# A change to a kernel

A Trainium2 kernel in raw Bass. Each change is traced through the code before it is run; then its result is given, and at the end why.

## The inputs

From the reference program:

~~~python
D_MODEL = 1024
BATCH = 1
SEQ = 256
DEPTH = 1
NSA_HEADS = 8
NSA_KV_HEADS = 2
NSA_GROUP = NSA_HEADS // NSA_KV_HEADS
NSA_HEAD_DIM = 128
CMP_BLOCK = 32
CMP_STRIDE = 16
CMP_HIDDEN = 256
SEL_BLOCK = 64
SEL_TOPK = 16
WINDOW = 512
NSA_Q_BLOCK = 64
MLA_HEADS = 8
MLA_Q_RANK = 384
MLA_KV_RANK = 256
MLA_NOPE_DIM = 128
MLA_ROPE_DIM = 64
MLA_QK_DIM = MLA_NOPE_DIM + MLA_ROPE_DIM
MLA_V_DIM = 128
MLA_Q_BLOCK = 128
D_FF = 2816
CONV_WIDTH = 3
ROPE_THETA = 10000.0
NORM_EPS = 1e-6
NEG_INF = -1e30
SEL_FORCE = 1e9
W_NSA_Q = NSA_HEADS * NSA_HEAD_DIM
W_NSA_KV = NSA_KV_HEADS * NSA_HEAD_DIM
IN_SPLITS = (W_NSA_Q,
             W_NSA_KV, W_NSA_KV,
             W_NSA_KV, W_NSA_KV,
             W_NSA_KV, W_NSA_KV,
             3 * NSA_HEADS,
             MLA_Q_RANK, MLA_KV_RANK,
             MLA_ROPE_DIM,
             2 * D_MODEL)
IN_WIDTH = sum(IN_SPLITS)
IN_OFFSETS = tuple(int(v) for v in np.cumsum(IN_SPLITS)[:-1])
DEPTH_2 = 2
N_ODD = DEPTH_2 // 2
def setup_inputs(seed=0):
    out = dict(first_inputs(seed))
    for name, value in second_inputs(seed + 1).items():
        if name != "x":
            out[name + "_2"] = value
    return out
def setup_inputs(seed=0):
    import zlib
    import numpy as np
    out = dict(_drawn_inputs(seed))
    spreads = {}
    factors = {'attn_norm': 7.677,
     'nsa_q_norm': 8.0,
     'nsa_kc_norm': 8.0,
     'nsa_ks_norm': 8.0,
     'nsa_kw_norm': 8.0,
     'cmp_k_pe': 3.802,
     'mla_cq_norm': 8.0,
     'mla_ckv_norm': 8.0,
     'mla_q_norm': 8.0,
     'mla_k_norm': 8.0,
     'b_conv': 39.477,
     'b_pw1_2': 52.765,
     'ln_b_2': 121.58,
     'b_pw2_2': 71.248,
     'ffn_norm': 8.0,
     'cmp_v_pe': 2.955,
     'norm_mix_pre_2': 11.499,
     'norm_mix_post_2': 27.969,
     'norm_ffn_pre_2': 13.598,
     'norm_ffn_post_2': 27.461,
     'b_dw_2': 34.159,
     'ln_g_2': 40.904,
     'b_forget_2': 8.0}
    for name, (base, spread) in spreads.items():
        noise = np.random.default_rng([zlib.crc32(name.encode()), seed]).standard_normal(out[name].shape)
        drawn = base * np.exp(spread * noise) if base else spread * noise
        out[name] = __import__('jax').numpy.asarray(drawn.astype(out[name].dtype))
    for name, factor in factors.items():
        out[name] = (out[name] * factor).astype(out[name].dtype)
    return out
~~~

## The kernel

This version passes the check below. Parts that the changes do not touch are left out, as marked.

~~~python
from contextlib import ExitStack
import numpy as np
import concourse.bass as bass
from concourse import mybir
F32 = mybir.dt.float32
F32R = mybir.dt.float32r
ACT = mybir.ActivationFunctionType
ALU = mybir.AluOpType
AX = mybir.AxisListType.X
D, S = 1024, 256
NF = 22
NEG = -1e30
EPS = 1e-6
def _param_table():
    names = [("attn_norm", 8), ("ffn_norm", 8), ("b_ada", 48), ("c", 8), ("nsa_q_norm", 1), ("nsa_kc_norm", 1),
             ("nsa_ks_norm", 1), ("nsa_kw_norm", 1), ("q_sw", 1), ("ks_sw", 1), ("kw_sw", 1),
             ("cmp_k_pe", 32), ("cmp_v_pe", 32), ("mla_cq_norm", 3), ("mla_ckv_norm", 2),
             ("mq_nope", 1), ("mk_nope", 1), ("mq_rope", 1), ("mk_rope", 1), ("mq_rsw", 1), ("mk_rsw", 1),
             ("w_conv", 132), ("b_conv", 44), ("mix_pre", 16), ("mix_post", 16), ("ffn_pre", 16), ("ffn_post", 16),
             ("short", 12), ("b_pw1", 16), ("w_dw", 248), ("b_dw", 8), ("ln_g", 8), ("ln_b", 8), ("b_pw2", 8),
             ("b_forget", 8)]
    at, out = 0, {}
# ... lines 23 to 26 left out
PT_, NPAR = _param_table()
CT_ = {}
NCON = 0
# ... lines 30 to 34 left out
UNITS = {
# ... lines 36 to 44 left out
RAW = {"ada", "ck1", "ck2", "cv1", "cv2"}
class Eng:
    def __init__(self, e, sem):
        self.e, self.sem, self.n, self.seen = e, sem, 0, {}
    def wait(self, *toks):
        for t in toks:
            if t is None:
                continue
            if isinstance(t, list):
                self.wait(*t)
                continue
            sem, v = t
            if self.seen.get(sem.name, 0) < v:
                self.seen[sem.name] = v
                self.e.wait_ge(sem, v)
    def op(self, fn, *after):
        self.wait(*after)
        self.n += 1
        fn(self.e).then_inc(self.sem, 1)
        return (self.sem, self.n)
    def raw(self, fn, *after):
        self.wait(*after)
        fn(self.e)
    def dma(self, fn, sem, n, *after):
        self.wait(*after)
        fn(self.e).then_inc(sem, 16)
        return (sem, 16 * n)
class Bank:
    def __init__(self, t):
        self.t, self.free = t, []
def build(nc, ins, out):
    ctx = ExitStack()
    cnt = [0]
    def sb(shape, dt=F32, c=None, name=None):
        cnt[0] += 1
        return (c or ctx).enter_context(nc.sbuf_tensor(name or f"t{cnt[0]}", shape, dt))
    def sem(n):
        return ctx.enter_context(nc.semaphore(n))
    P, A, V, G, Y = (Eng(e, sem(n)) for e, n in ((nc.tensor, "s_pe"), (nc.scalar, "s_act"), (nc.vector, "s_dve"),
                                                 (nc.gpsimd, "s_pool"), (nc.sync, "s_sp")))
    def now():
        return [(E.sem, E.n) for E in (P, A, V, G)]
# ... lines 87 to 89 left out
    X = sb([128, 8, 256], name="X")
    t_par = Y.dma(lambda e: e.dma_start(par[:], ins["par"]), s_in[0], 1)
    def pc(name, i=0, n=1):
        a = PT_[name][0]
        return par[:, a + i:a + i + n]
    ones = sb([128, 128], name="ones")
    t_ones = V.op(lambda e: e.memset(ones[:], 1.0))
    def cc(name, a=0, b=None):
        o, k = CT_[name]
        return con[:, o + a:o + (k if b is None else b)]
    NR, NS = 5, 2
    rawt = [sb([128, 2048], name=f"raw{i}") for i in range(NR)]
# ... lines 102 to 104 left out
    order = []
    def seq(name, a=0, b=None):
        for i in range(a, len(UNITS[name]) if b is None else b):
            order.append((name, i))
    for i in range(4):
        seq("ada", 4 + i, 5 + i), seq("ada", i, i + 1)
        if i == 1:
            seq("win", 0, 1)
    seq("win", 1, 2)
    for i in range(6):
        seq("win", 2 + i, 3 + i)
        if i % 2:
            seq("ada", 8 + i // 2, 9 + i // 2)
    for n, a in (("ck", 11), ("cv", 13)):
        for i in range(4):
            seq(n + "1", i, i + 1)
            if i % 2:
                seq("ada", a + i // 2, a + i // 2 + 1)
        seq(n + "2")
    for i in range(3):
        seq("win", 10 + i, 11 + i)
        if i:
            seq("ada", 14 + i, 15 + i)
    seq("win", 8, 10)
    seq("wg")
    seq("uq"), seq("ukv")
    for i in range(8):
        seq("win", 13 + i, 14 + i)
        if i < 3:
            seq("ada", 17 + i, 18 + i)
    seq("wo")
    for i in range(22):
        seq("up", i, i + 1)
        if 4 <= i < 8:
            seq("ada", 16 + i, 17 + i)
    seq("down")
    seq("win2"), seq("wf2"), seq("wout2"), seq("f0"), seq("g0")
    seq("pw1"), seq("pw2"), seq("f1"), seq("g1")
    off = {}
    for n, us in UNITS.items():
        o = 0
        for i, (nk, w) in enumerate(us):
            off[(n, i)] = (o, nk, w)
            o += 128 * nk * w
    raw_free = [[] for _ in range(NR)]
# ... lines 150 to 153 left out
    def push_dma():
        i = st["dma"]
        if i >= len(order) or (i >= NR and i - NR not in gone):
            return
        st["dma"] += 1
        o, nk, w = off[order[i]]
        r = i % NR
        src = ins[order[i][0]][o:o + 128 * nk * w].rearrange("(p f) -> p f", p=128)
        t = Y.dma(lambda e: e.dma_start(rawt[r][:, 0:nk * w], src), s_w[r], i // NR + 1, *raw_free[r])
        slots[i] = dict(r=r, nk=nk, w=w, t=t)
    def push_split():
# ... lines 165 to 185 left out
        u.update(s=s, tok=tok)
        gone.add(i)
        push_dma()
        push_dma()
    def take(name, ahead=2):
        i = st["next"]
        st["next"] += 1
        assert order[i][0] == name, (order[i], name)
        while st["split"] < st["dma"] and (
                st["split"] <= i or (st["nsplit"] - st["nrel"] < NS and st["split"] <= i + ahead)):
            push_split()
        u = slots[i]
        u["i"] = i
        return u
    def release(u, tok):
        if "s" in u:
            split_free[u["s"]] = [tok]
            st["nrel"] += 1
        else:
            raw_free[u["r"]] = [tok]
            gone.add(u["i"])
            push_dma()
            push_dma()
# ... lines 209 to 214 left out
    banks = [Bank(ctx.enter_context(nc.psum_tensor(f"ps{i}", [128, 512], F32))) for i in range(8)]
    gb, mb = banks[0:3], banks[3:8]
    rot = {"g": 0, "m": 0}
    def gbank():
        rot["g"] += 1
        return gb[rot["g"] % 3]
    def mbank():
        rot["m"] += 1
        return mb[rot["m"] % 4]
    PR = ((0, 0), (0, 1), (1, 0))
    class Act:
        def __init__(self, nch, c=None):
            self.h, self.l = sb([128, nch, 256], F32R, c), sb([128, nch, 256], F32R, c)
            self.tok = [None] * nch
            self.used = []
        def hl(self):
            return (self.h, self.l)
    def split_act(act, k, src, after, n=1):
        h = A.op(lambda e: e.activation(act.h[:, k:k + n, :], src, ACT.Copy), after, *act.used)
        l = V.op(lambda e: e.tensor_tensor(act.l[:, k:k + n, :], src, act.h[:, k:k + n, :].bitcast(F32), ALU.subtract),
                 h, after, *act.used)
        for j in range(n):
            act.tok[k + j] = [h, l]
        return l
    def mm_fm(u, act, bank, col, first=True, k0=0, start=True, stop=True, last=True):
        P.wait(*bank.free) if first else None
        w, nk = u["w"], u["nk"]
        wt = (hit[u["s"]], lot[u["s"]])
        t = None
        fold = not (start and stop)
        for m in range(2):
            for kt in range(nk):
                P.wait(act.tok[k0 + kt], u["tok"][kt >= u["half"]])
                for j, (a, b) in enumerate(PR):
                    f = kt == 0 and j == 0 and (start and (m == 0 or not fold))
                    z = kt == nk - 1 and j == 2 and stop
                    lhs = wt[a][:, kt * w + col + m * 128:kt * w + col + m * 128 + 128]
                    rhs = act.hl()[b][:, k0 + kt, :]
                    dst = bank.t[:, m * 256:(m + 1) * 256]
                    fn = (lambda e, dst=dst, lhs=lhs, rhs=rhs, f=f, z=z:
                          e.matmul(dst, lhs, rhs, start=f, stop=z, skip_group_check=fold))
                    if m == 1 and kt == nk - 1 and j == 2:
                        t = P.op(fn)
                    else:
                        P.raw(fn)
        return t
    def mm_tm(u, act, bank, col, width):
        P.wait(*bank.free)
        w, nk = u["w"], u["nk"]
        wt = (hit[u["s"]], lot[u["s"]])
        for t in range(2):
            for kt in range(nk):
                P.wait(act.tok[kt], u["tok"][kt >= u["half"]])
                for j, (a, b) in enumerate(PR):
                    lhs = act.hl()[b][:, kt, t * 128:(t + 1) * 128]
# ... lines 270 to 278 left out
    H = Act(8)
    tmpc = ExitStack()
    sqt = [sb([128, 512], name=f"sq{i}") for i in range(2)]
    sq_free = [[], []]
# ... lines 283 to 286 left out
    tm_free = [[] for _ in range(4)]
    def tmp():
        cntr["tmp"] += 1
        i = cntr["tmp"] % 4
        return i, tm[i], tm_free[i]
    def v2(t):
        return t.rearrange("p (k t) -> p k t", t=256)
# ... lines 294 to 297 left out
        def __init__(self, n):
            self.bank, self.n, self.i, self.t = banks[7], n, 0, None
        def add(self, src, after, k=2, square=True):
            if square:
                cntr["sq"] += 1
                s = cntr["sq"] % 2
                sq = v2(sqt[s][:])[:, 0:k, :]
                t = A.op(lambda e: e.activation(sq, src, ACT.Square), after, *sq_free[s])
            else:
                sq, t = src, after
            P.wait(t)
            if self.i == 0:
                P.wait(*self.bank.free)
            for j in range(k):
                f, z = self.i == 0, self.i == self.n - 1
                self.i += 1
                fn = (lambda e, j=j, f=f, z=z: e.matmul(self.bank.t[:, 0:256], ones[:], sq[:, j, :], start=f, stop=z))
                if j == k - 1:
                    self.t = P.op(fn)
                else:
                    P.raw(fn, )
            if square:
                sq_free[s] = [self.t]
            return self.t
    def rstd_from(ps_ap, dim, after, n=256, eps=0):
        cntr["rst"] += 1
        s = cntr["rst"] % 2
        r = rst[s][:, 0:n]
        t1 = A.op(lambda e: e.activation(r, ps_ap, ACT.Ln, bias=epst[:, eps:eps + 1], scale=1.0 / dim),
                  after, t_eps, *rst_free[s])
        t2 = A.op(lambda e: e.activation(r, r, ACT.Exp, scale=-0.5), t1)
        return s, r, t1, t2
    def stat_of(src, src_toks):
        st_ = Stat(8)
        for k in range(0, 8, 2):
            st_.add(src[:, k:k + 2, :], [src_toks[k], src_toks[k + 1]])
        return st_
    def rms_parts(src, src_toks, gain, add, st_):
# ... lines 336 to 338 left out
        def lo(k, i, t, a, h):
            if add is None:
                fn = lambda e: e.tensor_tensor(H.l[:, k, :], t[:, 0:256], H.h[:, k, :].bitcast(F32), ALU.subtract)
            else:
                fn = lambda e: e.scalar_tensor_tensor(out=H.l[:, k, :], in0=t[:, 0:256], scalar=add(k),
                                                      in1=H.h[:, k, :].bitcast(F32), op0=ALU.add, op1=ALU.subtract)
            l = V.op(fn, h, a, *H.used)
            H.tok[k] = [h, l]
            tm_free[i] = [l]
        def chunk(k):
            i, t, fr = tmp()
            a = V.op(lambda e: e.scalar_tensor_tensor(out=t[:, 0:256], in0=src[:, k, :], scalar=gain(k), in1=r,
                                                      op0=ALU.mult, op1=ALU.mult), t2, src_toks[k], g_tok[0], *fr)
            rst_free[s] = [a]
            if add is None:
                h = A.op(lambda e: e.activation(H.h[:, k, :], t[:, 0:256], ACT.Copy), a, *H.used)
            else:
                h = A.op(lambda e: e.activation(H.h[:, k, :], t[:, 0:256], ACT.Identity, bias=add(k)), a, *H.used)
            pend.append((k, i, t, a, h))
            if len(pend) > 2:
                lo(*pend.pop(0))
        def finish():
            while pend:
                lo(*pend.pop(0))
        return chunk, finish
    def rms_h(src, src_toks, gain, add=None, st_=None):
        chunk, finish = rms_parts(src, src_toks, gain, add, st_ or stat_of(src, src_toks))
        for k in range(8):
            chunk(k)
        finish()
    g_tok = [None]
    V.wait(t_par)
    A.wait(t_par)
    x_toks = [t_x] * 8
    cs = sb([128, 8], name="cs")
    mod = sb([128, 48], name="mod")
    gmod = sb([128, 16], name="gmod")
    ce = sb([128, 8], name="ce")
# ... lines 377 to 379 left out
    t_cs = V.op(lambda e: e.tensor_tensor(cs[:], pc("c", 0, 8), ce[:], ALU.mult), a)
    mod_tok = [None] * 48
    later = []
    def flush():
        while later:
            later.pop(0)()
    def ada_on_pe(ui, x):
        u = take("ada", 0)
        r = rawt[u["r"]]
        b = mbank()
        P.wait(*b.free)
        P.wait(u["t"], t_cs)
        for kt in range(8):
            fn = lambda e: e.matmul(b.t[0:1, 0:256], cs[:, kt:kt + 1], r[:, kt * 256:kt * 256 + 256], start=kt == 0,
                                    stop=kt == 7)
            t = P.op(fn) if kt == 7 else P.raw(fn)
        release(u, t)
        c = A.op(lambda e: e.activation(x[0:1, 0:256], b.t[0:1, 0:256], ACT.Copy), t)
        b.free = [c]
        def turn():
            b = mbank()
            P.wait(*b.free)
            P.wait(c)
            P.raw(lambda e: e.matmul(b.t[:, 0:1], x[0:1, 0:128], ones[0:1, 0:1], start=True, stop=True))
            p = P.op(lambda e: e.matmul(b.t[:, 1:2], x[0:1, 128:256], ones[0:1, 0:1], start=True, stop=True))
            e_ = V.op(lambda e: e.tensor_tensor(mod[:, 2 * ui:2 * ui + 2], b.t[:, 0:2], pc("b_ada", 2 * ui, 2), ALU.add), p)
            b.free = [e_]
            mod_tok[2 * ui] = mod_tok[2 * ui + 1] = e_
        later.append(turn)
    def ada_unit(ui, ahead=2, own=None):
        u = take("ada", ahead)
        i, x, fr = tmp() if own is None else (None, own, [])
        r = rawt[u["r"]]
        V.wait(u["t"], t_cs, *fr)
        t = [None, None]
        for kt in range(8):
            o = x[:, (kt % 2) * 256:(kt % 2) * 256 + 256]
            w = r[:, kt * 256:kt * 256 + 256]
            c1 = cs[:, kt:kt + 1]
            if kt < 2:
                t[kt] = V.op(lambda e: e.tensor_scalar(o, w, c1, None, ALU.mult))
            else:
                t[kt % 2] = V.op(lambda e: e.scalar_tensor_tensor(out=o, in0=w, scalar=c1, in1=o, op0=ALU.mult,
                                                                  op1=ALU.add), t[kt % 2])
        release(u, t[1])
        def sums():
            b = mbank()
            P.wait(*b.free)
            P.wait(t)
            for m in range(2):
                for j in range(2):
                    fn = lambda e: e.matmul(b.t[:, m:m + 1], x[:, j * 256 + m * 128:j * 256 + m * 128 + 128],
                                            ones[:, 0:1], start=j == 0, stop=j == 1)
                    if m == 1 and j == 1:
                        p = P.op(fn)
                    else:
                        P.raw(fn)
            if own is None:
                tm_free[i] = [p]
            e_ = V.op(lambda e: e.tensor_tensor(mod[:, 2 * ui:2 * ui + 2], b.t[:, 0:2], pc("b_ada", 2 * ui, 2), ALU.add), p)
            b.free = [e_]
            mod_tok[2 * ui] = mod_tok[2 * ui + 1] = e_
        later.append(sums)
    def win_part(u, b, k0, k1):
        if k0 == 0:
            P.wait(*b.free)
        wt = (hit[u["s"]], lot[u["s"]])
        for kt in range(k0, k1):
            P.wait(H.tok[kt], u["tok"][kt >= u["half"]])
# ... lines 449 to 456 left out
    def tail(j):
        later.pop(0)()
        later.pop(0)()
        g_tok[0] = V.op(lambda e: e.scalar_tensor_tensor(
            out=gmod[:, 2 * j:2 * j + 2], in0=mod[:, 8 + 2 * j:10 + 2 * j], scalar=1.0, in1=pc("attn_norm", 2 * j, 2),
            op0=ALU.add, op1=ALU.mult), mod_tok[9 + 2 * j])
        A.wait(mod_tok[2 * j])
        chunk(2 * j)
        chunk(2 * j + 1)
        finish()
# ... lines 467 to 469 left out
    for j in range(4):
        ada_unit(4 + j, 0, sums[j][0])
        ada_on_pe(j, sums[j][1])
        if j == 0:
            A.wait(t_x)
            V.wait(t_x)
            chunk, finish = rms_parts(X, x_toks, lambda k: gmod[:, k:k + 1], lambda k: mod[:, k:k + 1],
                                      stat_of(X, x_toks))
        else:
            tail(j - 1)
        if j == 1:
            u0, b0 = take("win", 0), gbank()
    win_part(u0, b0, 0, 6)
    tail(3)
# ... lines 484 to 508 left out
    def make_tab(n, g, gs, c, s, *after):
        G.op(lambda e: e.tensor_scalar(tabs[n][0][:], cc(c), pc(g), None, ALU.mult), *after)
        tab_tok[n] = G.op(lambda e: e.tensor_scalar(tabs[n][1][:], cc(s), pc(gs), None, ALU.mult))
# ... lines 512 to 518 left out
    def bc2(t, n=2):
        return t.unsqueeze(1).to_broadcast([128, n, 256])
    def rope_pair(z, zs_ap, tab, dst, rr, toks):
        C, S_ = tabs[tab]
        n = z.shape[1]
        C, S_ = (C[:] if tab != "plain" else C), (S_[:] if tab != "plain" else S_)
# ... lines 525 to 538 left out
    def head_pair(bank, t, tab, dst, norm, done):
        i, zt, fr = tmp()
        zc = A.op(lambda e: e.activation(zt[:], bank.t[:], ACT.Copy), t, *fr)
        if norm:
            cntr["sq"] += 1
            s = cntr["sq"] % 2
            sq = sqt[s]
            tq = A.op(lambda e: e.activation(sq[:], bank.t[:], ACT.Square), t, *sq_free[s])
        bank.free = [zc] + ([tq] if norm else [])
        def second():
            rr = None
            pmb = mbank()
            ps = P.op(lambda e: e.matmul(pmb.t[:], cc("perm64"), zt[:], start=True, stop=True), zc, *pmb.free)
            if norm:
                smb = mbank()
                tp = P.op(lambda e: e.matmul(smb.t[:], ones[:], sq[:], start=True, stop=True), tq, *smb.free)
                sq_free[s] = [tp]
                ri, r, ta, tb = rstd_from(smb.t[:], 128, tp, 512)
                smb.free = [ta]
                rr = (v2(r), tb)
            t2, t4 = rope_pair(v2(zt[:]), v2(pmb.t[:]), tab, dst, rr, [ps, zc])
            pmb.free = [t2]
            tm_free[i] = [t4, ps]
            if norm:
                rst_free[ri] = [t4]
            done(t4)
        later.append(second)
    q_tok, k_tok, v_tok = [], {}, {}
    xc_tok = [None, None]
    t_xb = [None, None]
    def make_xb(kv, pe, tx):
        for g in range(2):
            for jj in range(2):
                src = xc[kv][:, g, 16 * jj:16 * jj + 240].rearrange("p (n r) -> p n r", r=16)
                dst = xb[kv][:, 16 * jj:16 * jj + 16, 15 * g:15 * g + 15].rearrange("p r n -> p n r")
                pb = pc(pe, 16 * jj, 16).unsqueeze(1).to_broadcast([128, 15, 16])
                t_xb[kv] = G.op(lambda e: e.tensor_tensor(dst, src, pb, ALU.add), tx)
    head_pair(b0, t0, "plain", xc[0][:], False, lambda t: make_xb(0, "cmp_k_pe", t))
    u = take("win")
    b = gbank()
    t = mm_fm(u, H, b, 0)
    release(u, t)
# ... lines 581 to 584 left out
    make_xb(1, "cmp_v_pe", t_xcv)
    flush()
    for i in range(6):
        u = take("win")
        b = gbank()
        t = mm_fm(u, H, b, 0)
        release(u, t)
        flush()
        if i < 4:
            head_pair(b, t, "q", q[:, 2 * i:2 * i + 2, :], True, lambda t: q_tok.extend([t, t]))
        else:
            n, dst = (("ks", ks), ("kw", kw))[i - 4]
            head_pair(b, t, n, dst[:], True, lambda t, n=n: k_tok.update({n: t}))
        if i % 2:
            ada_unit(8 + i // 2)
    flush()
    def sigmoid_mul(dst, z, e1, after):
        a = A.op(lambda e: e.activation(e1, z, ACT.Exp, scale=-1.0), after)
        a = V.op(lambda e: e.tensor_scalar(e1, e1, 1.0, None, ALU.add), a)
        a = V.op(lambda e: e.reciprocal(e1, e1), a)
        return V.op(lambda e: e.tensor_tensor(dst, z, e1, ALU.mult), a)
    t_kc = t_vc = None
    for kv, nm in enumerate(("ck", "cv")):
        b = gbank()
        P.wait(*b.free)
        P.wait(t_xb[kv])
        for ui in range(4):
            u = take(nm + "1")
            P.wait(u["t"])
            r = rawt[u["r"]]
            for j in range(8):
                jj = ui * 8 + j
                fn = lambda e: e.matmul(b.t[0:30, 0:256], xb[kv][:, jj, :], r[:, j * 256:j * 256 + 256],
                                        start=jj == 0, stop=jj == 31)
                if j == 7:
                    t = P.op(fn)
                else:
                    P.raw(fn)
            release(u, t)
            flush()
            if ui % 2:
                ada_unit(11 + 2 * kv + ui // 2)
        zrow = hrow[kv]
        b2_ = mbank()
        tz = A.op(lambda e: e.activation(zrow[:], b.t[0:30, 0:256], ACT.Copy), t)
        b.free = [tz]
        P.wait(tz, *b2_.free)
        P.raw(lambda e: e.transpose(b2_.t[:, 0:30], zrow[:, 0:128], cc("ident")[0:30, 0:30]))
        t = P.op(lambda e: e.transpose(b2_.t[:, 32:62], zrow[:, 128:256], cc("ident")[0:30, 0:30]))
        z = b2_.t[:, 0:64].rearrange("p (m n) -> p m n", n=32)[:, :, 0:30]
        th = sigmoid_mul(hid[2 * kv][:], z, hid[2 * kv + 1][:], t)
        b2_.free = [th]
        u = take(nm + "2")
        r = rawt[u["r"]]
        b = gbank()
        P.wait(*b.free)
        P.wait(u["t"], th)
        if kv == 0:
            P.raw(lambda e, r=r, b=b: e.matmul(b.t[:, 0:30], r[:, 0:128], hid[0][:, 0, :], start=True, stop=False))
            t = P.op(lambda e, r=r, b=b: e.matmul(b.t[:, 0:30], r[:, 128:256], hid[0][:, 1, :], start=False, stop=True))
            release(u, t)
            cntr["sq"] += 1
            s = cntr["sq"] % 2
            tq = A.op(lambda e, b=b, s=s: e.activation(sqt[s][:, 0:30], b.t[:, 0:30], ACT.Square), t, *sq_free[s])
            smb = mbank()
            tp = P.op(lambda e, s=s, smb=smb: e.matmul(smb.t[:, 0:30], ones[:], sqt[s][:, 0:30], start=True, stop=True),
                      tq, *smb.free)
            sq_free[s] = [tp]
            ri, r_, ta, tb = rstd_from(smb.t[:, 0:30], 128, tp, 30)
            smb.free = [ta]
# ... lines 655 to 676 left out
    CK = sb([128, 6, 256], c=cp)
# ... lines 678 to 685 left out
    for i in range(3):
        u = take("win")
        b = gbank()
        t = mm_fm(u, H, b, 0)
        release(u, t)
        tc = A.op(lambda e, b=b, i=i: e.activation(CK[:, 2 * i:2 * i + 2, :], v2(b.t[:]), ACT.Copy), t, *bar)
        b.free = [tc]
        ck_tok += [tc, tc]
        flush()
        if i:
            ada_unit(14 + i)
    def latent_norm(act, k0, n, gn, st_):
        ri, r, ta, tb = rstd_from(st_.bank.t[:, 0:256], 128 * n, st_.t)
        st_.bank.free = [ta]
        lat = []
        def lo(k, i, t, a, h):
            l = V.op(lambda e: e.tensor_tensor(act.l[:, k, :], t[:, 0:256], act.h[:, k, :].bitcast(F32), ALU.subtract),
                     h, a, *act.used)
            act.tok[k] = [h, l]
            tm_free[i] = [l]
        for k in range(n):
            i, t, fr = tmp()
            a = V.op(lambda e: e.scalar_tensor_tensor(out=t[:, 0:256], in0=CK[:, k0 + k, :], scalar=pc(gn, k), in1=r,
                                                      op0=ALU.mult, op1=ALU.mult), tb, *fr)
            h = A.op(lambda e: e.activation(act.h[:, k, :], t[:, 0:256], ACT.Copy), a, *act.used)
            lat.append((k, i, t, a, h))
            if len(lat) > 1:
                lo(*lat.pop(0))
        lo(*lat.pop(0))
        rst_free[ri] = [a]
    def latent_stat(k0, n):
        s_ = Stat(n)
        for k in range(n):
            s_.add(CK[:, k0 + k:k0 + k + 1, :], ck_tok[k0 + k], k=1)
        return s_
    for n, dst, act, k0, m, gn in (("vs", vs, cqn, 0, 3, "mla_cq_norm"), ("vw", vw, ckvn, 3, 2, "mla_ckv_norm")):
        u = take("win")
        b = gbank()
        t = mm_tm(u, H, b, 0, 256)
        release(u, t)
        v_tok[n] = A.op(lambda e: e.activation(dst[:], v2(b.t[:]), ACT.Copy), t)
        b.free = [v_tok[n]]
        latent_norm(act, k0, m, gn, latent_stat(k0, m))
        flush()
    u = take("wg")
    b = gbank()
    t = mm_tm(u, H, b, 0, 24)
    release(u, t)
# ... lines 734 to 736 left out
    t_gt = V.op(lambda e: e.reciprocal(gt[:], gtmp[:]), t1)
    flush()
    t_sqkr = A.op(lambda e: e.activation(sqkr[:], CK[:, 5, :], ACT.Square), ck_tok[5])
    pmb = mbank()
# ... lines 741 to 743 left out
    CR = mqr
# ... lines 745 to 756 left out
        sq_free[s] = [tp]
        def second():
            ri, r, ta, tb = rstd_from(smb.t[:], 192, tp, 512)
            smb.free = [ta]
            tn = V.op(lambda e: e.scalar_tensor_tensor(out=nope, in0=nope, scalar=pc(gain), in1=v2(r),
                                                       op0=ALU.mult, op1=ALU.mult), tb, tq)
            tr = rope_part(v2(r), tb)
            rst_free[ri] = [tn, tr]
            return tn, tr
        return second
    pipe = []
    def staged(fn):
        pipe.append(fn)
        if len(pipe) > 1:
            pipe.pop(0)()
# ... lines 772 to 789 left out
        i, sqr, fr = tmp()
# ... lines 791 to 796 left out
        def rope_part(r, tb):
            V.op(lambda e: e.tensor_tensor(mqr[0:64, p_, :], mqr[0:64, p_, :], r[0:64, 0, :], ALU.mult), t4, tb)
            return V.op(lambda e: e.tensor_tensor(mqr[64:128, p_, :], mqr[64:128, p_, :], r[64:128, 1, :], ALU.mult))
# ... lines 800 to 802 left out
        def second():
            tn, tr = sec()
            for h in (2 * p_, 2 * p_ + 1):
                mq_tok[h], mqr_tok[h] = tn, tr
        return second
    def mk_pair(p_):
        def rope_part(r, tb):
            V.op(lambda e: e.tensor_tensor(mkr[0:64, 2 * p_, :], krb[0:64, :], r[0:64, 0, :], ALU.mult), t_krb, tb, t_mkr0)
            return V.op(lambda e: e.tensor_tensor(mkr[64:128, 2 * p_ + 1, :], krb[64:128, :], r[64:128, 1, :], ALU.mult))
        sec = mla_pair(mk[:, 2 * p_:2 * p_ + 2, :], knope_tok[p_], sqkr[:], ("ones_lo", "ones_lo"), t_sqkr,
                       "mk_nope", rope_part)
        def second():
            tn, tr = sec()
            for h in (2 * p_, 2 * p_ + 1):
                mk_tok[h], mkr_tok[h] = tn, tr
        return second
# ... lines 819 to 843 left out
    def soft_tiles(c, after):
        Pb[:] = [sb([128, 384], c=c) for _ in range(3)]
        PTb[:] = [sb([128, 384], c=c) for _ in range(2)]
        sm[:] = [sb([128, 8], c=c) for _ in range(3)]
        pb_free[:] = [list(after) for _ in range(3)]
        pt_free[:] = [list(after) for _ in range(2)]
    soft_tiles(cp2, after_cp)
    SB, TB, OB = [banks[3], banks[4]], [banks[5], banks[6]], banks[7]
    class Job:
        def __init__(self, lhs, rhs, deps, vals, vdep, scale, gate=None, mask=None, start=True, stop=True, cmp=0,
                     done=None):
            self.lhs, self.rhs, self.deps, self.vals, self.vdep = lhs, rhs, deps, vals, vdep
            self.scale, self.gate, self.mask, self.masktok = scale, gate, mask, None
            self.start, self.stop, self.cmp, self.done = start, stop, cmp, done
# ... lines 858 to 896 left out
    def stage_norm(j):
        if j.cmp:
            return
        p, s = Pb[j.n % 3], sm[j.n % 3]
        r = V.op(lambda e: e.reciprocal(s[:, 6:8], s[:, 4:6]), j.tx)
        if j.gate is not None:
            r = V.op(lambda e: e.tensor_tensor(s[:, 6:8], s[:, 6:8], j.gate, ALU.mult), r, t_gt)
        V.op(lambda e: e.tensor_scalar(p[:, 0:128], p[:, 0:128], s[:, 6:7], None, ALU.mult), r)
        j.tp = V.op(lambda e: e.tensor_scalar(p[:, 128:384], p[:, 128:384], s[:, 7:8], None, ALU.mult), r)
# ... lines 906 to 942 left out
    def run_jobs(jobs, fill, prep=None):
        for m, j in enumerate(jobs):
            j.m = m
        n = len(jobs)
        for i in range(-2, n + 1):
            if i + 2 < n:
                stage_scores(jobs[i + 2])
            if 0 <= i + 1 < n:
                stage_norm(jobs[i + 1])
            if 0 <= i < n:
                stage_turn(jobs[i])
            if i + 2 < n:
                stage_softmax(jobs[i + 2])
            if prep:
                prep(i + 4)
            if 0 <= i - 1:
                stage_pv(jobs[i - 1])
            if fill and i >= -1:
                f = fill.pop(0)
                if f:
                    f()
        while fill:
            f = fill.pop(0)
            if f:
                f()
# ... lines 968 to 974 left out
    def gate_unit(i):
        def f():
            u = take("win")
            b = gbank()
            t = mm_fm(u, H, b, 0)
            release(u, t)
            c = A.op(lambda e: e.activation(gates[:, 2 * i:2 * i + 2, :], v2(b.t[:]), ACT.Tanh, scale=0.5), t, *after_cp)
            b.free = [c]
            gate_tok[2 * i] = gate_tok[2 * i + 1] = c
            H.used = [t]
            flush()
            if i < 3:
                ada_unit(17 + i)
        return f
    cgate = [gate_unit(0), gate_unit(1)]
    b = SB[0]
    P.wait(*b.free)
    P.wait(t_kc, *q_tok)
    for t_ in range(2):
        for h in range(8):
            o = (t_ * 8 + h) * 15
            fn = lambda e, o=o, t_=t_, h=h: e.matmul(b.t[:, o:o + 15], q[:, h, t_ * 128:(t_ + 1) * 128],
# ... lines 997 to 1003 left out
    SC = 128.0 ** -0.5
    c4 = cs_[:].rearrange("p (t h) n -> p t h n", t=2)
    def cm(name):
        return cc(name).rearrange("p (t n) -> p t n", t=2).unsqueeze(2).to_broadcast([128, 2, 8, 15])
    def per(x):
        return x.unsqueeze(2).to_broadcast([128, 16, 15])
# ... lines 1010 to 1025 left out
    def nsa_done(h):
        def f(t):
            d = V.op(lambda e: e.scalar_tensor_tensor(out=gates[:, h, :], in0=gates[:, h, :], scalar=1.0,
                                                      in1=OB.t[:, 0:256], op0=ALU.add, op1=ALU.mult), t, gate_tok[h])
            OB.free = [d]
            ga_tok[h] = d
        return f
    comb_tok = [None] * 8
    def mla_done(h):
        def f(t):
            i, x, fr = tmp()
            d = V.op(lambda e: e.scalar_tensor_tensor(out=x[:, 0:256], in0=gates[:, 8 + h, :], scalar=1.0,
                                                      in1=OB.t[:, 0:256], op0=ALU.add, op1=ALU.mult), t,
                     gate_tok[8 + h], *fr)
            OB.free = [d]
            d = V.op(lambda e: e.tensor_tensor(x[:, 0:256], x[:, 0:256], gates[:, h, :], ALU.add), d, ga_tok[h])
            l = split_act(H, h, x[:, 0:256].unsqueeze(1), d)
            tm_free[i] = [l]
        return f
# ... lines 1045 to 1049 left out
    for h in range(8):
        g = h // 4
        for br, (kk, vv, kt_, vt_) in enumerate(((ks, vs, k_tok["ks"], v_tok["vs"]), (kw, vw, k_tok["kw"], v_tok["vw"]))):
            jobs.append(Job([q[:, h, :]], [kk[:, g, :]], [q_tok[h], kt_],
                            (vv[:, 0, g * 128:(g + 1) * 128], vv[:, 1, g * 128:(g + 1) * 128]), vt_, SC,
                            gate=gt4[:, :, h, 1 + br], start=br == 0, stop=False))
        jobs.append(Job(None, None, None, None, t_vc, SC, cmp=h + 1, start=False, stop=True, done=nsa_done(h)))
    for h in range(8):
        jobs.append(Job([mq[:, h, :], mqr[:, h // 2, :]], [mk[:, h, :], mkr[:, h, :]],
                        [mq_tok[h], mqr_tok[2 * (h // 2)], mqr_tok[2 * (h // 2) + 1], mk_tok[h], mkr_tok[h]],
                        (mv[:, 0, h * 128:(h + 1) * 128], mv[:, 1, h * 128:(h + 1) * 128]), mv_tok, 192.0 ** -0.5,
                        done=mla_done(h)))
    run_jobs(jobs, fill)
    def resid(name, act, gate, nk3=False, bias=None):
        toks = [None] * 8
        st_ = Stat(8)
        for c_ in range(4):
            b = gbank()
            for g3 in range(3 if nk3 else 1):
                u = take(name)
                t = mm_fm(u, act, b, 0, first=g3 == 0, k0=8 * g3, start=g3 == 0, stop=(g3 == 2 or not nk3))
                release(u, t)
            if c_:
                st_.add(X[:, 2 * c_ - 2:2 * c_, :], toks[2 * c_ - 1])
            for m in range(2):
                k = 2 * c_ + m
                toks[k] = V.op(lambda e, b=b, m=m, k=k: e.scalar_tensor_tensor(
                    out=X[:, k, :], in0=b.t[:, m * 256:(m + 1) * 256], scalar=gate(k), in1=X[:, k, :],
                    op0=ALU.mult, op1=ALU.add), t)
            b.free = [toks[2 * c_ + 1]]
        st_.add(X[:, 6:8, :], toks[7])
        act.used = [t]
        return toks, st_
    V.wait(*mod_tok[0:40])
    t_hg = V.op(lambda e: e.tensor_scalar(mod[:, 16:24], mod[:, 16:24], 0.5, None, ALU.mult))
    V.wait(t_hg)
    x_toks, x_st = resid("wo", H, lambda k: mod[:, 16 + k:17 + k])
    bar = now()
    cp2.close()
    ph.close()
    uw, uw_free, gls = [], [], []
    def ffn_tiles(after):
        c = ExitStack()
        gls[:] = [Act(NF, c)]
        gls[0].used = list(after)
        uw[:] = [sb([128, 2, 256], c=c) for _ in range(3)]
        uw_free[:] = [list(after) for _ in range(3)]
        return c
    def ffn_up(name, conv):
        pend = []
        def late_hi(q):
            q["h"] = A.op(lambda e: e.activation(gls[0].h[:, q["c"], :], q["x"][:, 0:256], ACT.Copy), q["m"], *gls[0].used)
        def late_lo(q):
            l = V.op(lambda e: e.tensor_tensor(gls[0].l[:, q["c"], :], q["x"][:, 0:256],
                                               gls[0].h[:, q["c"], :].bitcast(F32), ALU.subtract), q["h"], q["m"],
                     *gls[0].used)
            gls[0].tok[q["c"]] = [q["h"], l]
            tm_free[q["i"]] = [l]
        def silu_mul(q):
            w = q["w"]
            a2 = A.op(lambda e: e.activation(w[:, 1, :], w[:, 1, :], ACT.Silu), q["a"])
            q["m"] = V.op(lambda e: e.tensor_tensor(q["x"][:, 0:256], w[:, 0, :], w[:, 1, :], ALU.mult), a2, q["a"],
                          *q["fr"])
            uw_free[q["wi"]] = [q["m"]]
        for c_ in range(NF):
            u = take(name)
            b = gbank()
            t = mm_fm(u, H, b, 0)
            release(u, t)
            z = v2(b.t[:])
            wi = c_ % 3
            w = uw[wi]
            i, x, fr = tmp()
            q = dict(c=c_, i=i, x=x, fr=fr, wi=wi, w=w)
            p = pend.pop(0) if pend else None
            if conv:
                if p:
                    silu_mul(p)
                a = [None, None]
                for m in range(2):
                    a[m] = A.op(lambda e: e.activation(w[:, m, :], z[:, m, :], ACT.Identity, bias=pc("b_conv", 2 * c_ + m),
                                                       scale=pc("w_conv", (2 * c_ + m) * 3 + 2)), t, *uw_free[wi])
                t_id = a[1]
# ... lines 1133 to 1143 left out
            else:
                if p:
                    late_hi(p)
                a2 = A.op(lambda e: e.activation(w[:, 0, :], z[:, 0, :], ACT.Silu), t, *uw_free[wi])
                if p:
                    late_lo(p)
                q["m"] = V.op(lambda e: e.tensor_tensor(x[:, 0:256], w[:, 0, :], z[:, 1, :], ALU.mult), a2, *fr)
                uw_free[wi] = [q["m"]]
                b.free = [q["m"]]
            pend.append(q)
            if conv:
                flush()
                if 4 <= c_ < 8:
                    ada_unit(16 + c_)
        p = pend.pop(0)
        if conv:
            silu_mul(p)
        late_hi(p)
        late_lo(p)
        H.used = [t]
    g_tok[0] = V.op(lambda e: e.scalar_tensor_tensor(out=gmod[:, 8:16], in0=mod[:, 32:40], scalar=1.0,
                                                     in1=pc("ffn_norm", 0, 8), op0=ALU.add, op1=ALU.mult))
    rms_h(X, x_toks, lambda k: gmod[:, 8 + k:9 + k], lambda k: mod[:, 24 + k:25 + k], st_=x_st)
    fc = ffn_tiles(bar)
    ffn_up("up", True)
    x_toks, x_st = resid("down", gls[0], lambda k: mod[:, 40 + k:41 + k], nk3=True)
    fc.close()
    bar = now()
    Mt = sb([128, 8, 256])
    m_free = [bar]
    def project_m(name, act, nk3=False, bias=None):
        st_ = Stat(8)
        pend = []
        for c_ in range(4):
            b = gbank()
            for g3 in range(3 if nk3 else 1):
                u = take(name)
                t = mm_fm(u, act, b, 0, first=g3 == 0, k0=8 * g3, start=g3 == 0, stop=(g3 == 2 or not nk3))
                release(u, t)
            if bias is None:
                tc = A.op(lambda e, b=b, c_=c_: e.activation(Mt[:, 2 * c_:2 * c_ + 2, :], v2(b.t[:]), ACT.Copy), t, *m_free[0])
            else:
                for m in range(2):
                    tc = A.op(lambda e, b=b, c_=c_, m=m: e.activation(
                        Mt[:, 2 * c_ + m, :], b.t[:, m * 256:(m + 1) * 256], ACT.Identity, bias=bias(2 * c_ + m)), t,
                        *m_free[0])
            b.free = [tc]
# ... lines 1191 to 1195 left out
        st_.add(Mt[:, 2 * k:2 * k + 2, :], tk)
        act.used = [t]
        return st_
    def post(st_, gain, stat=True):
# ... lines 1200 to 1218 left out
    def add(k, a):
        V.op(lambda e: e.tensor_tensor(X[:, k, :], X[:, k, :], Mt[:, k, :], ALU.add), a)
# ... lines 1221 to 1288 left out
    H.used = [t]
# ... lines 1290 to 1326 left out
    def fox_done(p_):
        def f(t):
            i, x, fr = tmp()
            d = A.op(lambda e: e.activation(x[:, 0:256], OB.t[:, 0:256], ACT.Copy), t, *fr)
            OB.free = [d]
            l = split_act(yc, 4 + p_, x[:, 0:256].unsqueeze(1), d)
            tm_free[i] = [l]
        return f
# ... lines 1335 to 1340 left out
    def prep(h):
        if 0 <= h < 8:
            mh_free[h % 3] = [jobs[h - 3].tm] if h >= 3 else []
            _, jobs[h].masktok = fox_mask(h)
# ... lines 1345 to 1348 left out
    x_toks, x_st = post(st_, lambda k: pc("mix_post", k))
# ... lines 1350 to 1357 left out
    x_toks, x_st = post(st_, lambda k: pc("ffn_post", k))
    ph = ExitStack()
    rms_h(X, x_toks, lambda k: pc("mix_pre", 8 + k), st_=x_st)
    U = sb([128, 8, 286], c=ph)
    Cv = sb([128, 8, 256], c=ph)
    mu = sb([128, 256], c=ph)
    NPE = 10
# ... lines 1365 to 1370 left out
    def taps_pe(c_):
        b = mbank()
        P.wait(*b.free)
        P.wait(dg_tok[c_], du_tok[c_])
        for k in range(NPE):
            fn = lambda e: e.matmul(b.t[:, 0:256], dg[(c_ % 2) * NPE + k][:], U[:, c_, k:k + 256], start=k == 0,
                                    stop=k == NPE - 1)
            if k == NPE - 1:
                ct_tok[c_] = P.op(fn)
            else:
                P.raw(fn)
        return b
    def conv_end(c_, b):
        cv = Cv[:, c_, :]
        cv_tok[c_] = V.op(lambda e: e.tensor_tensor(cv, cv, b.t[:, 0:256], ALU.add), chain[c_], ct_tok[c_])
        b.free = [cv_tok[c_]]
    for c_ in range(8):
# ... lines 1388 to 1391 left out
        i, x, fr = tmp()
# ... lines 1393 to 1406 left out
        cv = Cv[:, c_, :]
# ... lines 1408 to 1427 left out
    H.used = [t]
# ... lines 1429 to 1441 left out
    def ln_lo(k, i, x, a, h):
        l = V.op(lambda e: e.tensor_tensor(H.l[:, k, :], x[:, 0:256], H.h[:, k, :].bitcast(F32), ALU.subtract), h, a)
        H.tok[k] = [h, l]
        tm_free[i] = [l]
    for k in range(8):
        i, x, fr = tmp()
# ... lines 1448 to 1457 left out
    x_toks, x_st = post(st_, lambda k: pc("mix_post", 8 + k))
# ... lines 1459 to 1466 left out
    x_toks, x_st = post(st_, lambda k: pc("ffn_post", 8 + k), False)
# ... lines 1468 to 1475 left out
def _cols(v):
    return np.asarray(v).reshape(-1, 128).T
def _units(w, ks, cols):
    parts = []
    kt = w.reshape(-1, 128, w.shape[1])
    for c in cols:
        for k in ks:
            parts.append(kt[k[0]:k[1]][:, :, c].transpose(1, 0, 2).reshape(-1))
    return np.concatenate(parts)
# ... lines 1485 to 1487 left out
    def put(n, a):
        o, k = CT_[n]
        c[:, o:o + k] = a
# ... lines 1491 to 1518 left out
_OFFS = np.cumsum([0, 1024, 256, 256, 256, 256, 256, 256, 24, 384, 256, 64, 2048])
# ... lines 1520 to 1523 left out
    def put(n, a):
        o, k = PT_[n]
        par[:, o:o + k] = a
# ... lines 1527 to 1557 left out
    def blocks(a, n, w=256):
        return [np.arange(a + w * j, a + w * (j + 1)) for j in r(n)]
    o = _OFFS
    win = i["w_in"][0]
# ... lines 1562 to 1577 left out
    def pairs(n, f):
        return [np.concatenate([np.arange(128 * c, 128 * c + 128), np.arange(f + 128 * c, f + 128 * c + 128)]) for c in r(n)]
# ... lines 1580 to 1591 left out
def kernel(**inputs):
    import concourse.bacc as _bacc
    from concourse.bass_utils import run_bass_kernel_spmd as _run
    arrays = _layout(inputs)
    nc = _bacc.Bacc("TRN2", target_bir_lowering=False, num_devices=1)
    ins = {n: nc.dram_tensor(n, a.shape, F32, kind="ExternalInput").ap() for n, a in arrays.items()}
    out = nc.dram_tensor("out", (128, 2048), F32, kind="ExternalOutput").ap()
    build(nc, ins, out)
    r = _run(nc, [arrays], core_ids=[0])
    y = r.results[0]["out"]
    return np.ascontiguousarray(y.reshape(128, 8, 256).transpose(2, 1, 0).reshape(1, 256, 1024))
~~~

## The check

Each version is built for the chip and then run in the instruction-level simulator with its race detector on. The run must end, and the outputs must be finite and agree with the reference within bounds. A version can fail by a data race, a semaphore race, a deadlock, NaN or inf, wrong values, a read of memory that it has not written, or a refusal by the build. The simulator fills memory that was never written with NaN and refuses most reads of bytes that still belong to an earlier tile.

## Change 1, to the kernel above

~~~diff
--- before.py
+++ after.py
@@ -113,31 +113,18 @@
     seq("win", 1, 2)
     for i in range(6):
         seq("win", 2 + i, 3 + i)
-        if i % 2:
-            seq("ada", 8 + i // 2, 9 + i // 2)
-    for n, a in (("ck", 11), ("cv", 13)):
-        for i in range(4):
-            seq(n + "1", i, i + 1)
-            if i % 2:
-                seq("ada", a + i // 2, a + i // 2 + 1)
-        seq(n + "2")
-    for i in range(3):
-        seq("win", 10 + i, 11 + i)
-        if i:
-            seq("ada", 14 + i, 15 + i)
-    seq("win", 8, 10)
+    seq("ck1"), seq("ck2"), seq("cv1"), seq("cv2")
+    seq("win", 10, 13), seq("win", 8, 10)
     seq("wg")
     seq("uq"), seq("ukv")
     for i in range(8):
         seq("win", 13 + i, 14 + i)
-        if i < 3:
-            seq("ada", 17 + i, 18 + i)
-    seq("wo")
-    for i in range(22):
-        seq("up", i, i + 1)
-        if 4 <= i < 8:
-            seq("ada", 16 + i, 17 + i)
-    seq("down")
+        seq("ada", 8 + i, 9 + i)
+    for i in range(4):
+        seq("wo", i, i + 1), seq("ada", 16 + i, 17 + i)
+    seq("up")
+    for i in range(4):
+        seq("down", 3 * i, 3 * i + 2), seq("ada", 20 + i, 21 + i), seq("down", 3 * i + 2, 3 * i + 3)
     seq("win2"), seq("wf2"), seq("wout2"), seq("f0"), seq("g0")
     seq("pw1"), seq("pw2"), seq("f1"), seq("g1")
     off = {}
@@ -386,7 +373,7 @@
     def ada_on_pe(ui, x):
         u = take("ada", 0)
         r = rawt[u["r"]]
-        b = mbank()
+        b = gbank()
         P.wait(*b.free)
         P.wait(u["t"], t_cs)
         for kt in range(8):
@@ -397,7 +384,7 @@
         c = A.op(lambda e: e.activation(x[0:1, 0:256], b.t[0:1, 0:256], ACT.Copy), t)
         b.free = [c]
         def turn():
-            b = mbank()
+            b = gbank()
             P.wait(*b.free)
             P.wait(c)
             P.raw(lambda e: e.matmul(b.t[:, 0:1], x[0:1, 0:128], ones[0:1, 0:1], start=True, stop=True))
@@ -406,9 +393,9 @@
             b.free = [e_]
             mod_tok[2 * ui] = mod_tok[2 * ui + 1] = e_
         later.append(turn)
-    def ada_unit(ui, ahead=2, own=None):
+    def ada_unit(ui, ahead=2, own=None, fr0=None):
         u = take("ada", ahead)
-        i, x, fr = tmp() if own is None else (None, own, [])
+        i, x, fr = tmp() if own is None else (None, own, fr0 or [])
         r = rawt[u["r"]]
         V.wait(u["t"], t_cs, *fr)
         t = [None, None]
@@ -423,7 +410,7 @@
                                                                   op1=ALU.add), t[kt % 2])
         release(u, t[1])
         def sums():
-            b = mbank()
+            b = gbank()
             P.wait(*b.free)
             P.wait(t)
             for m in range(2):
@@ -436,6 +423,8 @@
                         P.raw(fn)
             if own is None:
                 tm_free[i] = [p]
+            elif fr0 is not None:
+                fr0[:] = [p]
             e_ = V.op(lambda e: e.tensor_tensor(mod[:, 2 * ui:2 * ui + 2], b.t[:, 0:2], pc("b_ada", 2 * ui, 2), ALU.add), p)
             b.free = [e_]
             mod_tok[2 * ui] = mod_tok[2 * ui + 1] = e_
@@ -595,8 +584,6 @@
         else:
             n, dst = (("ks", ks), ("kw", kw))[i - 4]
             head_pair(b, t, n, dst[:], True, lambda t, n=n: k_tok.update({n: t}))
-        if i % 2:
-            ada_unit(8 + i // 2)
     flush()
     def sigmoid_mul(dst, z, e1, after):
         a = A.op(lambda e: e.activation(e1, z, ACT.Exp, scale=-1.0), after)
@@ -622,8 +609,6 @@
                     P.raw(fn)
             release(u, t)
             flush()
-            if ui % 2:
-                ada_unit(11 + 2 * kv + ui // 2)
         zrow = hrow[kv]
         b2_ = mbank()
         tz = A.op(lambda e: e.activation(zrow[:], b.t[0:30, 0:256], ACT.Copy), t)
@@ -692,8 +677,6 @@
         b.free = [tc]
         ck_tok += [tc, tc]
         flush()
-        if i:
-            ada_unit(14 + i)
     def latent_norm(act, k0, n, gn, st_):
         ri, r, ta, tb = rstd_from(st_.bank.t[:, 0:256], 128 * n, st_.t)
         st_.bank.free = [ta]
@@ -983,8 +966,7 @@
             gate_tok[2 * i] = gate_tok[2 * i + 1] = c
             H.used = [t]
             flush()
-            if i < 3:
-                ada_unit(17 + i)
+            ada_unit(8 + i, 2, sqt[i % 2], sq_free[i % 2])
         return f
     cgate = [gate_unit(0), gate_unit(1)]
     b = SB[0]
@@ -1060,7 +1042,7 @@
                         (mv[:, 0, h * 128:(h + 1) * 128], mv[:, 1, h * 128:(h + 1) * 128]), mv_tok, 192.0 ** -0.5,
                         done=mla_done(h)))
     run_jobs(jobs, fill)
-    def resid(name, act, gate, nk3=False, bias=None):
+    def resid(name, act, gate, ada0, nk3=False):
         toks = [None] * 8
         st_ = Stat(8)
         for c_ in range(4):
@@ -1069,21 +1051,28 @@
                 u = take(name)
                 t = mm_fm(u, act, b, 0, first=g3 == 0, k0=8 * g3, start=g3 == 0, stop=(g3 == 2 or not nk3))
                 release(u, t)
+                if g3 == 1 or not nk3:
+                    flush()
+                    ada_unit(ada0 + c_)
+            if nk3:
+                flush()
             if c_:
                 st_.add(X[:, 2 * c_ - 2:2 * c_, :], toks[2 * c_ - 1])
             for m in range(2):
                 k = 2 * c_ + m
                 toks[k] = V.op(lambda e, b=b, m=m, k=k: e.scalar_tensor_tensor(
                     out=X[:, k, :], in0=b.t[:, m * 256:(m + 1) * 256], scalar=gate(k), in1=X[:, k, :],
-                    op0=ALU.mult, op1=ALU.add), t)
+                    op0=ALU.mult, op1=ALU.add), t, mod_tok[40 + k] if nk3 else None)
             b.free = [toks[2 * c_ + 1]]
         st_.add(X[:, 6:8, :], toks[7])
+        flush()
         act.used = [t]
         return toks, st_
-    V.wait(*mod_tok[0:40])
+    flush()
+    V.wait(*mod_tok[0:32])
     t_hg = V.op(lambda e: e.tensor_scalar(mod[:, 16:24], mod[:, 16:24], 0.5, None, ALU.mult))
     V.wait(t_hg)
-    x_toks, x_st = resid("wo", H, lambda k: mod[:, 16 + k:17 + k])
+    x_toks, x_st = resid("wo", H, lambda k: mod[:, 16 + k:17 + k], 16)
     bar = now()
     cp2.close()
     ph.close()
@@ -1151,22 +1140,20 @@
                 uw_free[wi] = [q["m"]]
                 b.free = [q["m"]]
             pend.append(q)
-            if conv:
-                flush()
-                if 4 <= c_ < 8:
-                    ada_unit(16 + c_)
         p = pend.pop(0)
         if conv:
             silu_mul(p)
         late_hi(p)
         late_lo(p)
         H.used = [t]
+    A.wait(*mod_tok[0:40])
+    V.wait(*mod_tok[0:40])
     g_tok[0] = V.op(lambda e: e.scalar_tensor_tensor(out=gmod[:, 8:16], in0=mod[:, 32:40], scalar=1.0,
                                                      in1=pc("ffn_norm", 0, 8), op0=ALU.add, op1=ALU.mult))
     rms_h(X, x_toks, lambda k: gmod[:, 8 + k:9 + k], lambda k: mod[:, 24 + k:25 + k], st_=x_st)
     fc = ffn_tiles(bar)
     ffn_up("up", True)
-    x_toks, x_st = resid("down", gls[0], lambda k: mod[:, 40 + k:41 + k], nk3=True)
+    x_toks, x_st = resid("down", gls[0], lambda k: mod[:, 40 + k:41 + k], 20, nk3=True)
     fc.close()
     bar = now()
     Mt = sb([128, 8, 256])
~~~

### Trace

**1. The diff, hunk by hunk.**
- `order`: every `ada` unit from 8 on moves. Units 8..15 follow `win` 13..20, units 16..19 follow each `wo`, and units 20..23 sit before the third `down` of each group.
- `ada_on_pe`, `turn`, `sums`: `mbank()` (banks 3..6) becomes `gbank()` (banks 0..2).
- `ada_unit`: new `fr0`, read as waits and rewritten in `sums`.
- The q/k loop, the ck/cv loop and the CK loop lose their `ada_unit` calls.
- `gate_unit`: `ada_unit(8 + i, 2, sqt[i % 2], sq_free[i % 2])` for every i.
- `resid`: takes `ada0`, adds flushes and `ada_unit(ada0 + c_)`, and adds a wait on `mod_tok[40 + k]` for `down`.
- Before `wo`: a flush, and the wait is cut to `mod_tok[0:32]`. Before the FFN norm: A and V wait on `mod_tok[0:40]`. `ffn_up` loses its ada work.

**2. Does the take order match `order`?** `take` asserts names only, so the indices need checking too.
- Start: j=0 takes ada, ada. j=1 takes ada, ada, win. j=2 and j=3 take two ada each. This is unchanged.
- Then win 1, win 2..7, ck1×4, ck2, cv1×4, cv2, win 10..12, win 8..9, wg, uq and ukv now come with no ada between them, and the three loops take none.
- Gate i=0 takes win 13 and ada 8; i=3 takes win 16 and ada 11; i=7 takes win 20 and ada 15.
- `wo`, c_=0: `not nk3` is true, so wo 0 then ada 16. c_=3: wo 3 then ada 19.
- `down`, c_=0: g3=0 and g3=1 take down 0 and 1, ada 20 follows at `g3 == 1`, then down 2. c_=3 takes down 9, 10, ada 23, down 11.

The ada count is 8+8+4+4=24, and 24 pairs fill `mod`'s 48 columns. Names and indices agree.

**3. Can the weight ring starve or lock?** `push_dma` needs `i - NR` in `gone`. A raw unit enters `gone` at `release`, which `ada_unit` reaches before the next take. Each event pushes twice, so the ten raw units ck1..cv2 in a row each admit the unit five later. `push_split` is partly left out and unchanged. All added waits name tokens of operations already emitted, so no new wait points forward. No cycle is visible.

**4. The early win bank.** `b0 = gbank()` is taken at j==1, but its matmuls come only after the loop, while ada work now rotates over the same three banks. Is b0 overwritten in the middle of its accumulation?

Counting `rot["g"]`:
- j=0: `ada_on_pe` →1 (bank 1).
- j=1: →2 (bank 2); `tail(0)` →3 (bank 0) and 4 (bank 1); b0 →5 (bank 2).
- j=2: →6 (bank 0); `tail(1)` →7 (bank 1) and 8 (bank 2).
- j=3: →9 (bank 0); `tail(2)` →10 (bank 1) and 11 (bank 2).

So turns 1 and 2 use b0's bank, but both before any win matmul. `win_part(u0, b0, 0, 6)` then executes `if k0 == 0: P.wait(*b.free)`, and `b.free` is a field of the shared Bank object, by then turn 2's `[e_]`. V has finished reading. While the group is open, `tail(3)` takes 12 (bank 0) and 13 (bank 1), not bank 2. The next printed gbank is 14, bank 2, taken after `head_pair(b0, t0, ...)` has set `bank.free`. The lines from 484 to 508 are left out; nothing printed there takes a bank. The group survives, with no spare bank.

**5. Gate banks.** Gate i takes bank n, runs `mm_fm`, sets `b.free = [c]`, and only then does `flush()` let the previous `sums` take n+1. That one waits on its own free list and its V read sets a new one. TensorE writes and V/A reads are ordered bank by bank. The PSUM page of the Trainium skill makes any overlap of two engines in one bank and quadrant an error; the free tokens prevent it.

**6. Banks in `resid`.** For `wo`, c_=1: b=n is written, flush puts ada 16's sums in n+1, and V evacuates n afterwards. c_=2 starts at n+2 and its sums use n+3, which is the same bank as n, whose free is `toks[3]`. For `down`, the accumulation in n stays open across g3=0..2; the flush at g3==1 finds `later` empty because the previous group ended with a flush. The sums of ada 20+c_ run after `stop=True` and use n+1. Stat uses `banks[7]`. Nothing clears the open group's written bits.

**7. `sqt` as an ada scratch tile.** Each is 512 columns and ada writes halves 0:256 and 256:512, so it fits; fp32 in SBUF is legal for V and TensorE. It is allocated in `ctx`, so no close removes it, and every column read is written at kt=0 or kt=1.

WAR on entry: `V.wait(u["t"], t_cs, *fr)` waits for the last PE reader, which itself waited for the ACT Square writer.

Reuse: gate 0 writes `sqt[0]`; gate 1's flush reads it and sets `fr0[:] = [p]`; gate 2 receives the same list and waits on p. Gate 7's sums run in the new `flush()` after `run_jobs`. Then `st_.add` in `resid` squares into `sqt[s]` with `*sq_free[s]`, that same p.

**8. Could `fr0` be stale?** Other users rebind, as in `sq_free[s] = [tp]`. A rebind between `ada_unit` and its `sums` would leave p in a detached list and also overwrite the partial sums. Printed users are `Stat.add`, `head_pair`, the ck norm and `mla_pair`. The first three are not called among the printed gate or job lines. `mla_pair` sets `sq_free[s] = [tp]` before `second`, whose printed body touches no `sqt`, and uq/ukv precede win 13. The job stages, mq_pair and the lines from 1010 to 1025 and 1045 to 1049 are partly left out; no printed line there uses `sqt`.

**9. `tmp` tiles.** In `resid`, `ada_unit` uses `tmp()` with its free list, and `tm_free[i] = [p]` is set at the next flush, at most one ada later in `wo`. No other `tmp()` call is printed in `resid`, and its final flush runs before the norm or later phases take one.

**10. Are `mod` columns ready when read?**
- Gate columns 16..23 come from units 8..11 and are covered by `V.wait(*mod_tok[0:32])` after the flush. The halving into `t_hg` is waited for, as a same-engine read-after-write on V requires.
- Columns 24..39 come from units 12..19. `resid("wo")` ends with `flush()`, so all tokens exist before `A.wait(*mod_tok[0:40])` and the V one. ACT biases and `gmod` are covered.
- Columns 40..47: in `down`, c_=0, the flush after g3==2 sets `mod_tok[40]` and `[41]`, then the operation waits on `mod_tok[40 + k]`; c_=3 gives 46 and 47. No None is passed by late emission.

**11. Removed calls.** The three loops lose only ada work; head_pair and the ck code keep their own waits. In the ck loop, b is held over four flushes, which now run no gbank user. `mbank` shifts phase, but each printed user waits on `free`. In `mla_pair`, no ada mbank stood inside that stretch before either. `bar = now()` follows the new operations, so closing `ph`, `cp2` and `fc` covers them.

**12. Forecast.** No fault was followed to a failure. The riskiest new access is the ada matmul traffic in b0's bank, closed by `P.wait(*b.free)` in `win_part` together with rotations 12 and 13 missing bank 2. The second is `sqt` with `fr0`, closed by `V.wait(..., *fr)` and `fr0[:] = [p]`. The remaining doubt is an unseen `sqt` or gbank user in the left-out lines. The version is expected to pass.

Verdict before the run: it passes the check (chance of passing: 88 in 100).

### Result

The version passed the check.

## Why change 1 passed

A near version failed with a data race:

~~~text
RaceCondition: Single-core race (core 0)
WRITE(tm0) without proper synchronization with prior op READ(tm0) which is PE instruction #1707, but this WRITE is only synchronized with PE instructions through #1706.
Prior Instruction I-3627 :  PE Matmult out=[dt.float32@ps4_set:[[512, 128], [1, 1]]] in=[dt.float32@ones_set:[[128, 128], [1, 1]], dt.float32@tm0_set:[[512, 128], [1, 128]]] start_tensor_calc=True stop_tensor_calc=False tile_size=(128, 128) tile_position=(0, 0) 
[cut]
~~~

From that version to this one:

~~~diff
--- before.py
+++ after.py
@@ -374,5 +374,5 @@
         u = take("ada", 0)
         r = rawt[u["r"]]
-        b = mbank()
+        b = gbank()
         P.wait(*b.free)
         P.wait(u["t"], t_cs)
@@ -385,5 +385,5 @@
         b.free = [c]
         def turn():
-            b = mbank()
+            b = gbank()
             P.wait(*b.free)
             P.wait(c)
@@ -394,7 +394,7 @@
             mod_tok[2 * ui] = mod_tok[2 * ui + 1] = e_
         later.append(turn)
-    def ada_unit(ui, ahead=2, own=None):
+    def ada_unit(ui, ahead=2, own=None, fr0=None):
         u = take("ada", ahead)
-        i, x, fr = tmp() if own is None else (None, own, [])
+        i, x, fr = tmp() if own is None else (None, own, fr0 or [])
         r = rawt[u["r"]]
         V.wait(u["t"], t_cs, *fr)
@@ -411,5 +411,5 @@
         release(u, t[1])
         def sums():
-            b = mbank()
+            b = gbank()
             P.wait(*b.free)
             P.wait(t)
@@ -424,4 +424,6 @@
             if own is None:
                 tm_free[i] = [p]
+            elif fr0 is not None:
+                fr0[:] = [p]
             e_ = V.op(lambda e: e.tensor_tensor(mod[:, 2 * ui:2 * ui + 2], b.t[:, 0:2], pc("b_ada", 2 * ui, 2), ALU.add), p)
             b.free = [e_]
@@ -965,5 +967,5 @@
             H.used = [t]
             flush()
-            ada_unit(8 + i)
+            ada_unit(8 + i, 2, sqt[i % 2], sq_free[i % 2])
         return f
     cgate = [gate_unit(0), gate_unit(1)]
~~~

The easiest break is the scratch tile of the last gate's `ada_unit`. Its `sums` is deferred in `later`, and after gate 7 the next printed `flush()` stands behind `run_jobs(jobs, fill)`. `tm_free[i] = [p]` is recorded only when `sums` runs. Until then a `tmp()` caller gets a stale list, and `mla_done` calls `tmp()` eight times over four tiles.

The near version had `ada_unit(8 + i)`, so it used those tiles. Its message names a PE read of `tm0` with `ones`, start True and stop False, which is the `j == 0` matmul of `sums`. The write is synchronized only through PE #1706, one short of #1707. The writer is not printed. Likely it is the first vector write of a late `mla_done`, whose wait covers the PV matmul and its old `fr` but not the sums.

Here `ada_unit(8 + i, 2, sqt[i % 2], sq_free[i % 2])` uses `sqt`, which no printed job callback touches. `fr0[:] = [p]` orders the next gate two later, and the first `st_.add` of `resid`, behind the PE read. The rule comes from the message and the code: an overwrite must be synchronized with the reader's engine through the last read.

The starting kernel also deferred `sums`, but only for `i < 3`, so gate 3's flush ran the last one. The gates' places in `fill` are left out.

On a chip. No chip run of this version is shown, and a pass in the simulator leaves that open.

The trace in hindsight. The forecast was right. Steps 7 and 8 decided it: `sqt` carries the deferred sums, `fr0[:] = [p]` publishes the PE read, and no printed gate or job line rebinds `sq_free`. The trace did not name the `tmp()` reuse by `mla_done` that makes this choice necessary. Recounted: the rotations 1 to 14 of step 4, the unit order of step 2 and the `mod` columns of step 10 all agree. Steps 3, 4 and 8 leaned partly on left-out lines (`push_split`, the stretch after `tail(3)`, `mq_pair` and the job stages); the passing run settles those doubts for the simulator.

To carry over. When a deferred closure both reads a rotating scratch tile and publishes its free token, check every user of that rotation between the deferral and the flush, above all after the last loop trip, where no next trip flushes it.
